# A change to a kernel

A Trainium2 kernel in Tile for eight cores. Each change is traced through the code before it is run; then its result is given, and at the end why.

## The inputs

From the reference program:

~~~python
D_MODEL = 1024
BATCH = 1
SEQ = 512
DEPTH = 1
CTX_LEN = 256
GRID_W = 64
CHUNK = 64
EPS = 1e-6
RET_HEADS = 4
RET_DK = 256
RET_DV = 512
RET_QK = RET_HEADS * RET_DK
RET_V = RET_HEADS * RET_DV
ROPE_THETA = 10000.0
ROPE_FREQS = RET_DK // 4
SSD_INNER = 2 * D_MODEL
SSD_HEADDIM = 64
SSD_HEADS = SSD_INNER // SSD_HEADDIM
SSD_GROUPS = 8
SSD_HPG = SSD_HEADS // SSD_GROUPS
SSD_STATE = 128
SSD_BC = SSD_GROUPS * SSD_STATE
SSD_CONV_W = 5
SSD_CONV_DIM = SSD_INNER + 2 * SSD_BC
SSD_NORM_GROUP = SSD_INNER // SSD_GROUPS
N_BRANCH = 2
IN_SIZES = (RET_QK, RET_QK, RET_V, RET_V, SSD_INNER, SSD_CONV_DIM, 2 * SSD_HEADS, N_BRANCH * D_MODEL)
IN_OFFSETS = tuple(int(o) for o in np.cumsum(IN_SIZES)[:-1])
IN_DIM = int(sum(IN_SIZES))
kernel_name = 'hybrid_retention_ssd_dit_layer'
_first_inputs = setup_float32
~~~

The reference program's inputs, by name, type and shape, before any split over the cores:

~~~text
x: bfloat16 [1, 512, 1024]
c: bfloat16 [1, 1024]
ctx: bfloat16 [1, 256, 1024]
c_ctx: bfloat16 [1024]
w_mod: bfloat16 [1, 1024, 3072]
b_mod: bfloat16 [1, 3072]
norm_pre_w: bfloat16 [1, 1024]
norm_post_w: bfloat16 [1, 1024]
w_in: bfloat16 [1, 1024, 14400]
ret_decay: bfloat16 [1, 2, 4]
ret_gn_w: bfloat16 [1, 2048]
ssd_conv_w: bfloat16 [1, 5, 4096]
ssd_conv_b: bfloat16 [1, 4096]
ssd_dt_bias: bfloat16 [1, 2, 32]
ssd_a_log: bfloat16 [1, 2, 32]
ssd_D: bfloat16 [1, 32]
ssd_norm_w: bfloat16 [1, 2048]
w_ret_o: bfloat16 [1, 2048, 1024]
w_ssd_o: bfloat16 [1, 2048, 1024]
w_out: bfloat16 [1, 1024, 1024]
~~~

## The kernel

This version passes the check below. Lines that stand in the diff are not repeated here, as marked.

~~~python
import numpy as np
import ml_dtypes
import concourse.bass as bass
import concourse.tile as tile
from concourse import mybir
from concourse.kernels.custom_comms.mesh import (
    tile_mesh_allgather_device,
    tile_mesh_alltoall_device,
)
A8 = ("core_a", "core_b", "hbm")
GROUPS = [list(range(8))]
BF = mybir.dt.bfloat16
F32 = mybir.dt.float32
AF = mybir.ActivationFunctionType
ALU = mybir.AluOpType
# ... lines 16 to 23 stand in the diff
        "ssd_a_log": (None, None, A8),
        "ssd_D": (None, A8),
        "ssd_norm_w": (None, A8),
    }
def rope_tables():
    t = np.arange(512)
    inv = 10000.0 ** (-np.arange(64, dtype=np.float64) / 64)
    ang = np.concatenate(
        [np.outer(inv, t // 64), np.outer(inv, t % 64)], axis=0
    )
    return np.concatenate([np.cos(ang), np.sin(ang)], axis=1).astype(ml_dtypes.bfloat16)
def kernel(tc, ins, outs):
    nc = tc.nc
    V, S, G, T, SP = nc.vector, nc.scalar, nc.gpsimd, nc.tensor, nc.sync
    out = outs[0]
    rope_dram = nc.inline_tensor(rope_tables(), name="rope_table")
    pid = nc.partition_id()
    head = pid // 2
    with tc.sbuf_pool(name="sb", bufs=1) as sb, tc.psum_pool(
        name="ps", bufs=1
    ) as pp:
        def sbt(shape, dt, name, bufs=1, tag=None):
            return sb.tile(shape, dt, name=name, tag=tag or name, bufs=bufs)
        def pst(name, dt=F32, cols=512):
            return pp.tile([128, cols], dt, name=name, tag="pj", bufs=5)
        def psx(name, dt=F32, cols=512):
            return pp.tile([128, cols], dt, name=name, tag="px", bufs=3)
        loads = {}
        def gate(load, *after):
# ... lines 53 to 81 stand in the diff
        mlt = sbt([128, 128], F32, "mlt")
# ... lines 83 to 88 stand in the diff
        ident = sbt([128, 128], BF, "ident")
# ... lines 90 to 95 stand in the diff
        sel(mle, ALU.is_ge, -1)
        mgtb = sbt([128, 128], BF, "mgtb")
        mltb = sbt([128, 128], BF, "mltb")
        mleb = sbt([128, 128], BF, "mleb")
        mgeb = sbt([128, 128], BF, "mgeb")
        for o, i in ((mgtb, mgt), (mltb, mlt), (mleb, mle), (mgeb, mge)):
            V.tensor_copy(o[:], i[:])
        half = sbt([128, 128], F32, "half")
        G.memset(half[:], 0.0)
# ... lines 105 to 201 stand in the diff
        V.tensor_copy(cwx[:, 384:512], cwb[:, bass.ds(pid * 128 + 3072, 128)])
        pr2 = psx("pr2", BF, 64)
        for ct in range(4):
            T.transpose(pr2[:, 6 * ct : 6 * ct + 6], cwx[:, 128 * ct : 128 * ct + 128], ident[0:6, 0:6])
        v2 = sbt([128, 4, 6], F32, "v2")
        V.tensor_copy(v2[:].rearrange("p a b -> p (a b)"), pr2[:, 0:24])
        dgw = sbt([128, 20, 128], BF, "dgw", tag="xw")
        for ct in range(4):
            G.tensor_tensor(dgw[:, 5 * ct : 5 * ct + 5, :], ident[:].unsqueeze(1).to_broadcast([128, 5, 128]), v2[:, ct, 0:5].unsqueeze(2).to_broadcast([128, 5, 128]), ALU.mult)
        bcf = sbt([128, 22], F32, "bcf")
        V.tensor_copy(bcf[:], bcb[:])
        dgD = sbt([128, 4, 128], BF, "dgD")
        for h in range(4):
            V.tensor_scalar(dgD[:, h, :], ident[:], bcf[:, 16 + h : 17 + h], None, ALU.mult)
        negA = sbt([128, 8], F32, "negA")
        S.activation(negA[:], bcf[:, 8:16], AF.Exp)
        V.tensor_copy(wv[:, :, 256:260], wdt[:, :, bass.ds(pid * 4, 4)])
        V.tensor_copy(wv[:, :, 260:264], wdt[:, :, bass.ds(pid * 4 + 32, 4)])
        act = []
        for ct in range(4):
            raw = sbt([128, 516], BF, f"raw{ct}", 2, tag="raw")
            G.memset(raw[:, 0:2], 0.0)
            G.memset(raw[:, 514:516], 0.0)
            p = pst("pxl")
            for k in range(8):
                T.matmul(p[:], wx[:, k, 128 * ct : 128 * ct + 128], hl[:, k, :], start=(k == 0), stop=(k == 7))
            S.copy(raw[:, 2:514], p[:])
            nt = 512
            if ct < 3:
                rawc = sbt([128, 260], BF, f"rawc{ct}", 2, tag="rawc")
                G.memset(rawc[:, 0:2], 0.0)
                G.memset(rawc[:, 258:260], 0.0)
                pc = pst("pxc", F32, 256)
                for k in range(8):
                    T.matmul(pc[:], wx[:, k, 128 * ct : 128 * ct + 128], hc[:, k, :], start=(k == 0), stop=(k == 7))
                S.copy(rawc[:, 2:258], pc[:])
                nt = 768
            a = sbt([128, nt], BF, f"act{ct}")
            act.append(a)
            q = psx("pcv")
            for k in range(5):
                T.matmul(q[:], dgw[:, 5 * ct + k, :], raw[:, k : k + 512], start=(k == 0), stop=(k == 4))
            S.activation(a[:, nt - 512 : nt], q[:], AF.Silu, bias=v2[:, ct, 5:6])
            if ct < 3:
                q = psx("pcvc", F32, 256)
                for k in range(5):
                    T.matmul(q[:], dgw[:, 5 * ct + k, :], rawc[:, k : k + 256], start=(k == 0), stop=(k == 4))
                S.activation(a[:, 0:256], q[:], AF.Silu, bias=v2[:, ct, 5:6])
        xs0, xs1, bT, cT = act
        vt = sbt([128, 6, 256], BF, "vt")
        dtr = sbt([128, 6, 8], F32, "dtr")
        for t in range(6):
            p = pst("pv", F32, 264)
            for k in range(8):
                lh = hc[:, k, 128 * t : 128 * t + 128] if t < 2 else hl[:, k, 128 * (t - 2) : 128 * (t - 2) + 128]
                T.matmul(p[:], lh, wv[:, k, :], start=(k == 0), stop=(k == 7))
            S.copy(vt[:, t, :], p[:, 0:256])
            V.tensor_tensor(dtr[:, t, :], p[:, 256:264], bcf[:, 0:8], ALU.add)
        dtf = dtr[:].rearrange("p a b -> p (a b)")
        sp1 = sbt([128, 48], F32, "sp1")
        S.activation(sp1[:], dtf, AF.Abs)
        S.activation(sp1[:], sp1[:], AF.Exp, scale=-1.0)
        S.activation(sp1[:], sp1[:], AF.Ln, bias=1.0)
        dt = sbt([128, 6, 8], F32, "dt")
        V.scalar_tensor_tensor(dt[:].rearrange("p a b -> p (a b)"), dtf, 0.0, sp1[:], ALU.max, ALU.add)
        av = sbt([128, 6, 8], F32, "av")
        V.scalar_tensor_tensor(av[:], dt[:], -1.0, negA[:].unsqueeze(1).to_broadcast([128, 6, 8]), ALU.mult, ALU.mult)
        pcs = psx("pcs", F32, 144)
        T.matmul(pcs[:, 0:24], mgt[:], av[:, :, 0:4], start=True, stop=True)
        T.matmul(pcs[:, 24:48], mlt[:], av[:, :, 4:8], start=True, stop=True)
        T.matmul(pcs[:, 48:72], mle[:], av[:, :, 0:4], start=True, stop=True)
        T.matmul(pcs[:, 72:96], mge[:], av[:, :, 4:8], start=True, stop=True)
        T.matmul(pcs[:, 96:144], onesf[:], av[:].rearrange("p a b -> p (a b)"), start=True, stop=True)
        ee = sbt([128, 144], F32, "ee")
        S.activation(ee[:], pcs[:], AF.Exp)
        wfb = sbt([128, 6, 2, 4], F32, "wfb")
        eev = ee[:, 0:48].rearrange("p (d c h) -> p c d h", d=2, c=6)
        V.tensor_tensor(wfb[:], eev, dt[:].rearrange("p c (d h) -> p c d h", d=2), ALU.mult)
        eiv = ee[:, 48:96].rearrange("p (d c h) -> p c d h", d=2, c=6)
        etot = ee[:, 96:144].rearrange("p (c d h) -> p c d h", c=6, d=2)
        cos, sin = rope[:, 0:512], rope[:, 512:1024]
        def perm(w, nm):
# ... lines 284 to 290 stand in the diff
        perms = {}
        def qk_lat(w, nm):
            wview = perm(w, nm)
            raws = []
            for b in range(2):
                p = pst("pqk")
                for k in range(8):
                    T.matmul(p[:], wview[b][:, k, :], hl[:, k, :], start=(k == 0), stop=(k == 7))
                r = sbt([128, 512], BF, f"{nm}raw{b}", tag=f"qkraw{b}")
                S.copy(r[:], p[:])
                raws.append(r)
            res = []
            for b in range(2):
                o = sbt([128, 512], BF, f"{nm}rot{b}")
                t1 = sbt([128, 512], BF, "ropet", 2)
                t2 = sbt([128, 512], BF, "ropet", 2)
                V.tensor_tensor(t1[:], raws[b][:], cos, ALU.mult)
                V.tensor_tensor(t2[:], raws[1 - b][:], sin, ALU.mult)
                V.tensor_tensor(o[:], t1[:], t2[:], ALU.subtract if b == 0 else ALU.add)
                res.append(o)
            return res
        kl = qk_lat(wk, "k")
        kcx = []
        for b in range(2):
            p = pst("pkc", F32, 256)
            for k in range(8):
                T.matmul(p[:], perms["k"][b][:, k, :], hc[:, k, :], start=(k == 0), stop=(k == 7))
            r = sbt([128, 256], BF, f"kcx{b}")
            S.copy(r[:], p[:])
            kcx.append(r)
        ql = qk_lat(wq, "q")
        ui = sbt([128, 896], F32, "ui")
        G.iota(ui[:], pattern=[[1, 896]], base=-384, channel_multiplier=-1, allow_small_or_imprecise_dtypes=True)
        lg = sbt([128, 2], F32, "lg")
        l1 = sbt([128, 2], F32, "l1")
        S.activation(l1[:], bcf[:, 20:22], AF.Abs)
        S.activation(l1[:], l1[:], AF.Exp, scale=-1.0)
        S.activation(l1[:], l1[:], AF.Ln, bias=1.0)
        V.scalar_tensor_tensor(lg[:], bcf[:, 20:22], 0.0, l1[:], ALU.min, ALU.subtract)
        nlb = sbt([128, 1], F32, "nlb")
        V.tensor_scalar(nlb[:], lg[:, 1:2], -1.0, None, ALU.mult)
        lnq = -float(np.log(16.0))
        bfc = sbt([128, 3], F32, "bfc")
        V.memset(bfc[:, 2:3], lnq)
        V.tensor_scalar(bfc[:, 0:1], lg[:, 0:1], 256.0, lnq, ALU.mult, ALU.add)
        V.tensor_scalar(bfc[:, 1:2], lg[:, 1:2], 512.0, lnq, ALU.mult, ALU.add)
        tu = sbt([128, 896], F32, "tu")
        tb = sbt([128, 896], F32, "tb")
        V.tensor_scalar(tu[:], ui[:], 0.0, lg[:, 0:1], ALU.max, ALU.mult)
        V.tensor_scalar(tb[:], ui[:], 0.0, nlb[:, 0:1], ALU.min, ALU.mult)
        V.tensor_tensor(tu[:], tu[:], tb[:], ALU.add)
        dl = sbt([128, 896], BF, "dl")
        S.activation(dl[:], tu[:], AF.Exp, bias=bfc[:, 2:3])
        df = sbt([128, 640], F32, "df", tag="tu")
        db = sbt([128, 640], F32, "db", tag="tb")
        S.activation(df[:], ui[:, 256:896], AF.Exp, bias=bfc[:, 0:1], scale=lg[:, 0:1])
        S.activation(db[:], ui[:, 256:896], AF.Exp, bias=bfc[:, 1:2], scale=nlb[:, 0:1])
        dc = sbt([128, 640], BF, "dc")
        V.tensor_tensor(dc[:], df[:], db[:], ALU.add)
        pr = sbt([128, 6, 512], BF, "pr")
        for j in range(6):
            p = psx("psc")
            for b in range(2):
                lh = kcx[b][:, 128 * j : 128 * j + 128] if j < 2 else kl[b][:, 128 * (j - 2) : 128 * (j - 2) + 128]
                T.matmul(p[:], lh, ql[b][:], start=(b == 0), stop=(b == 1))
            if j < 2:
                o = 128 - 128 * j
                dec = dc[:, o : o + 512]
            else:
                o = 384 - 128 * (j - 2)
                dec = dl[:, o : o + 512]
            V.tensor_tensor(pr[:, j, :], p[:], dec, ALU.mult)
        xst = sbt([128, 6, 256], BF, "xst")
        bt = sbt([128, 6, 128], BF, "bt")
        for c in range(6):
            p = psx("ptr", BF, 384)
            T.transpose(p[:, 0:128], xs0[:, 128 * c : 128 * c + 128], ident[:])
            T.transpose(p[:, 128:256], xs1[:, 128 * c : 128 * c + 128], ident[:])
            T.transpose(p[:, 256:384], bT[:, 128 * c : 128 * c + 128], ident[:])
            S.copy(xst[:, c, :], p[:, 0:256])
            V.tensor_copy(bt[:, c, :], p[:, 256:384])
        xw = sbt([128, 6, 2, 256], BF, "xw")
        for c in range(6):
            V.tensor_tensor(
                xw[:, c].rearrange("p d (h e) -> p d h e", h=4),
                xst[:, c, :].rearrange("p (h e) -> p h e", h=4).unsqueeze(1).to_broadcast([128, 2, 4, 64]),
                wfb[:, c].unsqueeze(3).to_broadcast([128, 2, 4, 64]),
                ALU.mult,
            )
        st = sbt([128, 4, 2, 256], BF, "st")
        def contr(c, d):
            p = psx("pct", F32, 256)
            T.matmul(p[:], bt[:, c, :], xw[:, c, d, :], start=True, stop=True)
            return p
        def bch(c, d):
            return etot[:, c, d].unsqueeze(2).to_broadcast([128, 4, 64])
        def hv(ap):
            return ap.rearrange("p (h e) -> p h e", h=4)
        s0 = sbt([128, 2, 256], BF, "s0")
        for d in range(2):
            first, second = (0, 1) if d == 0 else (1, 0)
            p = contr(first, d)
            V.tensor_copy(s0[:, d, :], p[:])
            order = [2, 3, 4, 5] if d == 0 else [5, 4, 3, 2]
            prev = s0[:, d, :]
            steps = [second] + order[:3]
            for c, tgt in zip(steps, order):
                p = contr(c, d)
                tm = sbt([128, 256], BF, "stm", 4)
                V.tensor_tensor(hv(tm[:]), hv(prev), bch(c, d), ALU.mult)
                V.tensor_tensor(st[:, tgt - 2, d, :], tm[:], p[:], ALU.add)
                prev = st[:, tgt - 2, d, :]
        pS = psx("pS")
        for c in range(4):
            T.matmul(pS[:, 128 * c : 128 * c + 128], bT[:, 256 + 128 * c : 384 + 128 * c], cT[:, 128 * c : 128 * c + 128], start=True, stop=True)
        ssc = sbt([128, 4, 128], BF, "ssc")
        S.copy(ssc[:].rearrange("p c i -> p (c i)"), pS[:])
        ddt = sbt([128, 6, 4], F32, "ddt")
        V.tensor_tensor(ddt[:], dt[:, :, 0:4], dt[:, :, 4:8], ALU.subtract)
        pin = [sbt([128, 2, 4, 128], BF, f"pin{i}", tag=f"kperm{i}") for i in range(2)]
        for c in range(4):
            cc = c + 2
            rf = sbt([128, 4, 128], BF, "rf", 2)
            rb = sbt([128, 4, 128], BF, "rb", 2)
            G.tensor_tensor(rf[:], mleb[:].unsqueeze(1).to_broadcast([128, 4, 128]), av[:, cc, 0:4].unsqueeze(2).to_broadcast([128, 4, 128]), ALU.mult)
            G.tensor_tensor(rb[:], mgeb[:].unsqueeze(1).to_broadcast([128, 4, 128]), av[:, cc, 4:8].unsqueeze(2).to_broadcast([128, 4, 128]), ALU.mult)
            p = psx("pseg")
            T.matmul(p[:], mgtb[:], rf[:].rearrange("p h i -> p (h i)"), start=True, stop=False)
            T.matmul(p[:], mltb[:], rb[:].rearrange("p h i -> p (h i)"), start=False, stop=True)
            le = sbt([128, 4, 128], BF, "le", 2)
            S.activation(le[:].rearrange("p h i -> p (h i)"), p[:], AF.Exp)
            mm = sbt([128, 4, 128], BF, "mm", 2)
            for h in range(4):
# ... lines 424 to 429 stand in the diff
            for k in range(8):
                T.matmul(p[:], hl[:, k, 128 * t : 128 * t + 128], wzg[:, k, :], start=(k == 0), stop=(k == 7))
            S.activation(zg[:, t, :], p[:], AF.Silu)
        gsrc = sbt([128, 8, 2, 64], BF, "gsrc")
        grcv = sbt([128, 8, 128], BF, "grcv")
        for b in range(2):
            p = pst("pgt")
# ... lines 437 to 443 stand in the diff
            load(wro[i // 2][:, 2 * (i % 2) : 2 * (i % 2) + 2, :], wrov[:, 2 * i : 2 * i + 2, :])
        for i in range(4):
            load(wo[i // 2][:, 2 * (i % 2) : 2 * (i % 2) + 2, :], wov[:, 2 * i : 2 * i + 2, :])
        xres = sbt([128, 512], BF, "xres")
        for hf in range(2):
            load(xres[64 * hf : 64 * hf + 64, :], ins["x"][0][bass.ds(pid * 64, 64), 512 * hf : 512 * hf + 512])
        yz = sbt([128, 4, 256], BF, "yz", tag="tu")
        sq2 = sbt([128, 4], F32, "sq2")
        rs2 = sbt([128, 4], F32, "rs2")
        sj = sbt([128, 256], BF, "sj", 2)
        for c in range(4):
            p = psx("pin_")
            T.matmul(p[:], cT[:, 128 * c : 128 * c + 128], st[:, c].rearrange("p d f -> p (d f)"), start=True, stop=True)
            yi = sbt([128, 2, 256], BF, "yi", 2)
            V.tensor_tensor(
                yi[:].rearrange("p d (h e) -> p d h e", h=4),
                p[:].rearrange("p (d h e) -> p d h e", d=2, h=4),
                eiv[:, c + 2].unsqueeze(3).to_broadcast([128, 2, 4, 64]),
                ALU.mult,
            )
            py = psx("py", F32, 256)
            T.matmul(py[:], ident[:], yi[:, 0, :], start=True, stop=False)
            T.matmul(py[:], ident[:], yi[:, 1, :], start=False, stop=False)
            for h in range(4):
                hs = slice(64 * h, 64 * h + 64)
                T.matmul(py[:, hs], pin[c // 2][:, c % 2, h, :], xst[:, c + 2, hs], start=False, stop=False)
                T.matmul(py[:, hs], dgD[:, h, :], xst[:, c + 2, hs], start=False, stop=(h == 3))
            V.tensor_tensor(yz[:, c, :], py[:], zg[:, c, 0:256], ALU.mult)
            S.activation(sj[:], yz[:, c, :], AF.Square, accum_out=sq2[:, c : c + 1])
        V.tensor_scalar(sq2[:], sq2[:], 1.0 / 256, EPS, ALU.mult, ALU.add)
        G.tensor_tensor(rs2[:], sq2[:], negh[:, 0:4], ALU.pow)
        ssrc = sbt([128, 8, 2, 64], BF, "ssrc")
        srcv = sbt([128, 8, 128], BF, "srcv")
        rsrc = sbt([128, 8, 2, 64], BF, "rsrc")
        rrcv = sbt([128, 8, 128], BF, "rrcv", tag="qperm1")
        def transpose_out(y, dst, wcol):
            for kt in range(2):
# ... lines 481 to 503 stand in the diff
        var = sbt([128, 4], F32, "var")
        V.tensor_tensor(var[:], mom[:, 0:4], mom[:, 0:4], ALU.mult)
        V.scalar_tensor_tensor(var[:], mom[:, 4:8], EPS, var[:], ALU.add, ALU.subtract)
        rs3 = sbt([128, 4], F32, "rs3")
        G.tensor_tensor(rs3[:], var[:], negh[:, 0:4], ALU.pow)
        for i in range(4):
# ... lines 510 to 516 stand in the diff
            for ct in range(8):
                for k in range(16):
                    T.matmul(p[:, 64 * ct : 64 * ct + 64], w[k // 4][:, k % 4, 128 * ct : 128 * ct + 128], rcv[:, k // 2, 64 * (k % 2) : 64 * (k % 2) + 64], start=(k == 0), stop=(k == 15))
            o = sbt([128, 8, 64], BF, nm + "g")
            V.scalar_tensor_tensor(o[:], gv[:, :, b, :], 1.0, p[:].rearrange("p (c t) -> p c t", t=64), ALU.add, ALU.mult)
            return o
        os_ = oproj([wso[:, 4 * i : 4 * i + 4, :] for i in range(4)], srcv, 1, "pos")
        or_ = oproj(wro, rrcv, 0, "por")
# ... lines 525 to 531 stand in the diff
            T.matmul(pgw[64 * hf : 64 * hf + 64, 128 * (b % 4) : 128 * (b % 4) + 128], gw[:, b : b + 1].to_broadcast([128, 64]), ident[:], start=True, stop=True)
        gwb = sbt([128, 512], F32, "gwb", tag="qperm0")
        S.copy(gwb[:], pgw[:])
        po = pst("po")
        for ct in range(8):
            for hf in range(2):
                T.matmul(po[64 * hf : 64 * hf + 64, :], mg[:, ct, :], wo[ct // 4][:, ct % 4, 512 * hf : 512 * hf + 512], start=(ct == 0), stop=(ct == 7))
        so = sbt([128, 1], F32, "so")
        oj = sbt([128, 512], BF, "oj")
        S.activation(oj[:], po[:], AF.Square, accum_out=so[:])
        pss = psx("pss", F32, 2)
        T.matmul(pss[:, 0:1], half[:], so[:], start=True, stop=True)
        so2 = sbt([128, 1], F32, "so2")
        V.tensor_scalar(so2[:], pss[:, 0:1], 1.0 / 1024, 4 * EPS, ALU.mult, ALU.add)
        rs4 = sbt([128, 1], F32, "rs4")
        G.tensor_tensor(rs4[:], so2[:], negh[:, 0:1], ALU.pow)
        of = sbt([128, 512], F32, "of", tag="wgt")
        V.scalar_tensor_tensor(of[:], po[:], rs4[:, 0:1], gwb[:], ALU.mult, ALU.mult)
# ... lines 550 to 556 stand in the diff
~~~

## The check

Each version is built for the chip and then run in the instruction-level simulator with its race detector on. The run must end, and the outputs must be finite and agree with the reference within bounds. A version can fail by a data race, a semaphore race, a deadlock, NaN or inf, wrong values, a read of memory that it has not written, or a refusal by the build. The simulator fills memory that was never written with NaN and refuses most reads of bytes that still belong to an earlier tile. Tile gives a tile its slot at its first write; tiles of one tag take their slots in the order in which the code first writes them, while other ready work may be reordered; a deadlock over slots is found when the kernel is built.

## Change 1, to the kernel above

~~~diff
--- before.py
+++ after.py
@@ -16,8 +16,6 @@
 EPS = 1e-6
 def input_shard_spec():
     return {
-        "w_mod": (None, None, A8),
-        "b_mod": (None, A8),
         "ret_decay": (None, None, ("core_a", "core_b")),
         "ret_gn_w": (None, A8),
         "ssd_dt_bias": (None, None, A8),
@@ -53,29 +51,31 @@
             for a in after:
                 tc.add_manual_dep(load.ins, a.ins.name, mybir.DependencyInfo(mybir.DependencyClass.Sync, mybir.DependencyReason.DATA), reason="load order")
             return load
-        rows1 = sbt([39, 128], BF, "rows1")
-        wmod = sbt([128, 8, 384], BF, "wmod", tag="w2")
+        rowsa = sbt([16, 128], BF, "rowsa")
+        rowsb = sbt([11, 128], BF, "rowsb")
+        rowsc = sbt([12, 128], BF, "rowsc")
+        wmod = sbt([128, 2, 8, 128], BF, "wmod", tag="w2")
+        wmg = sbt([128, 8, 128], BF, "wmg", tag="qkraw0")
         xl = sbt([128, 4, 1024], BF, "xl", tag="w0")
         xc = sbt([128, 2, 1024], BF, "xc", tag="zg")
+        cwb = sbt([6, 4096], BF, "cwb", tag="w3")
+        bcb = sbt([128, 22], BF, "bcb")
+        wx = sbt([128, 8, 512], BF, "wx", tag="w1")
+        wv = sbt([128, 8, 264], BF, "wv")
+        wdt = sbt([128, 8, 64], BF, "wdt")
         xlv = ins["x"][0].rearrange("(a p) d -> p a d", p=128)
-        SP.dma_start(out=rows1[0:8, :], in_=ins["c"].rearrange("o (a p) -> (o a) p", p=128))
-        S.dma_start(out=wmod[:], in_=ins["w_mod"][0].rearrange("(k p) n -> p k n", p=128))
-        SP.dma_start(out=rows1[8:16, :], in_=ins["c_ctx"].rearrange("(a p) -> a p", p=128))
-        S.dma_start(out=xl[:, 0:2, :], in_=xlv[:, 0:2, :])
-        SP.dma_start(out=rows1[16:19, :], in_=ins["b_mod"].rearrange("o (a p) -> (o a) p", p=128))
-        S.dma_start(out=xl[:, 2:4, :], in_=xlv[:, 2:4, :])
-        SP.dma_start(out=rows1[19:27, :], in_=ins["norm_pre_w"].rearrange("o (a p) -> (o a) p", p=128))
-        SP.dma_start(out=rows1[27:35, :], in_=ins["norm_post_w"].rearrange("o (a p) -> (o a) p", p=128))
-        SP.dma_start(out=rows1[35:37, :], in_=ins["ret_gn_w"].rearrange("o (a p) -> (o a) p", p=128))
-        SP.dma_start(out=rows1[37:39, :], in_=ins["ssd_norm_w"].rearrange("o (a p) -> (o a) p", p=128))
-        cwb = sbt([6, 4096], BF, "cwb", tag="w3")
-        SP.dma_start(out=cwb[0:5, :], in_=ins["ssd_conv_w"][0])
-        SP.dma_start(out=cwb[5:6, :], in_=ins["ssd_conv_b"][:, :])
-        bcb = sbt([128, 22], BF, "bcb")
-        SP.dma_start(out=bcb[:, 0:8], in_=ins["ssd_dt_bias"].rearrange("o a b -> (o a b)").partition_broadcast(128))
-        SP.dma_start(out=bcb[:, 8:16], in_=ins["ssd_a_log"].rearrange("o a b -> (o a b)").partition_broadcast(128))
-        SP.dma_start(out=bcb[:, 16:20], in_=ins["ssd_D"].rearrange("o a -> (o a)").partition_broadcast(128))
-        SP.dma_start(out=bcb[:, 20:22], in_=ins["ret_decay"].rearrange("o a b -> (o a b)").partition_broadcast(128))
+        xcv = ins["ctx"][0].rearrange("(a p) d -> p a d", p=128)
+        wmv = ins["w_mod"][0].rearrange("(k p) n -> p k n", p=128)
+        bmv = ins["b_mod"].rearrange("o (b r p) -> r (o b) p", b=3, p=128)
+        win = ins["w_in"][0].rearrange("(k p) n -> p k n", p=128)
+        SP.dma_start(out=rowsa[0:8, :], in_=ins["c"].rearrange("o (a p) -> (o a) p", p=128))
+        wm1 = S.dma_start(out=wmod[:, 0], in_=wmv[:, :, bass.ds(pid * 128, 128)])
+        SP.dma_start(out=rowsa[8:16, :], in_=ins["c_ctx"].rearrange("(a p) -> a p", p=128))
+        wm2 = SP.dma_start(out=wmod[:, 1], in_=wmv[:, :, bass.ds(pid * 128 + 1024, 128)])
+        S.dma_start(out=xl[:, 0, :], in_=xlv[:, 0, :])
+        SP.dma_start(out=xl[:, 1, :], in_=xlv[:, 1, :])
+        S.dma_start(out=xl[:, 2, :], in_=xlv[:, 2, :])
+        SP.dma_start(out=xl[:, 3, :], in_=xlv[:, 3, :])
         onesf = sbt([128, 128], F32, "onesf")
         V.memset(onesf[:], 1.0)
         mgt = sbt([128, 128], F32, "mgt")
@@ -83,6 +83,8 @@
         mle = sbt([128, 128], F32, "mle")
         mge = sbt([128, 128], F32, "mge")
         idf = sbt([128, 128], F32, "idf")
+        warm = sbt([128, 1], F32, "warm")
+        S.activation(warm[:], onesf[:, 0:1], AF.Tanh)
         def sel(o, op, sign):
             G.affine_select(out=o[:], in_=onesf[:], pattern=[[-sign, 128]], compare_op=op, fill=0.0, base=0, channel_multiplier=sign)
         sel(idf, ALU.is_equal, 1)
@@ -90,6 +92,106 @@
         V.tensor_copy(ident[:], idf[:])
         negh = sbt([128, 8], F32, "negh")
         V.memset(negh[:], -0.5)
+        G.dma_start(out=rowsb[0:3, :], in_=bmv[bass.ds(pid, 1)].rearrange("r b p -> (r b) p"))
+        G.dma_start(out=rowsb[3:11, :], in_=ins["norm_pre_w"].rearrange("o (a p) -> (o a) p", p=128))
+        G.dma_start(out=cwb[0:5, :], in_=ins["ssd_conv_w"][0])
+        G.dma_start(out=cwb[5:6, :], in_=ins["ssd_conv_b"][:, :])
+        pr1 = psx("pr1", BF, 64)
+        T.transpose(pr1[:, 0:16], rowsa[:], ident[0:16, 0:16])
+        scb = sbt([128, 2, 8], BF, "scb")
+        th = sbt([128, 16], F32, "th")
+        S.activation(th[:], pr1[:, 0:16], AF.Tanh, scale=0.5)
+        V.scalar_tensor_tensor(scb[:].rearrange("p a b -> p (a b)"), th[:], 1.0, pr1[:, 0:16], ALU.add, ALU.mult)
+        pr1b = psx("pr1b", BF, 64)
+        T.transpose(pr1b[:, 0:11], rowsb[:], ident[0:11, 0:11])
+        v1b = sbt([128, 11], F32, "v1b")
+        V.tensor_copy(v1b[:], pr1b[:, 0:11])
+        pm = psx("pm", F32, 8)
+        for b in range(2):
+            for k in range(8):
+                T.matmul(pm[:, 2 * b : 2 * b + 2], wmod[:, b, k, :], scb[:, :, k], start=(k == 0), stop=(k == 7))
+        mods = sbt([128, 2, 2], F32, "mods")
+        V.scalar_tensor_tensor(mods[:], pm[:, 0:4].rearrange("p (a b) -> p a b", b=2), 0.5, v1b[:, 0:2].unsqueeze(2).to_broadcast([128, 2, 2]), ALU.mult, ALU.add)
+        modv = sbt([128, 8, 4], F32, "modv")
+        tile_mesh_allgather_device(tc, modv[:], mods[:].rearrange("p a b -> p (a b)"), "R p f -> S p R f", replica_groups=GROUPS, stream="mod")
+        lastsend = [tc.last_collective.last_trigger]
+        queue = []
+        def load(o, i, depth=2):
+            d = SP.dma_start(out=o, in_=i)
+            if len(queue) < depth:
+                gate(d, lastsend[0])
+            else:
+                gate(d, queue[-depth])
+            queue.append(d)
+        for t in range(2):
+            gate(SP.dma_start(out=xc[:, t, :], in_=xcv[:, t, :]), wm1, wm2)
+        load(wx[:, :, 0:128], win[:, :, bass.ds(pid * 256 + 8192, 128)], 4)
+        load(wx[:, :, 128:256], win[:, :, bass.ds(pid * 256 + 8320, 128)], 4)
+        load(wx[:, :, 256:384], win[:, :, bass.ds(pid * 128 + 10240, 128)], 4)
+        load(wx[:, :, 384:512], win[:, :, bass.ds(pid * 128 + 11264, 128)], 4)
+        SP.dma_start(out=bcb[:, 0:8], in_=ins["ssd_dt_bias"].rearrange("o a b -> (o a b)").partition_broadcast(128))
+        SP.dma_start(out=bcb[:, 8:16], in_=ins["ssd_a_log"].rearrange("o a b -> (o a b)").partition_broadcast(128))
+        load(wdt[:], win[:, :, 12288:12352], 4)
+        load(wv[:, :, 0:256], win[:, :, bass.ds(pid * 256 + 2048, 256)], 4)
+        SP.dma_start(out=bcb[:, 16:20], in_=ins["ssd_D"].rearrange("o a -> (o a)").partition_broadcast(128))
+        SP.dma_start(out=bcb[:, 20:22], in_=ins["ret_decay"].rearrange("o a b -> (o a b)").partition_broadcast(128))
+        wkq = sbt([128, 2, 8, 256], BF, "wkq", tag="w3")
+        wk, wq = wkq[:, 0], wkq[:, 1]
+        load(wk, win[:, :, bass.ds(head * 256 + 1024, 256)], 4)
+        load(wq, win[:, :, bass.ds(head * 256, 256)], 4)
+        rope = sbt([128, 1024], BF, "rope", tag="rsrc")
+        load(rope[:], rope_dram[:, :], 4)
+        wzg = sbt([128, 8, 512], BF, "wzg")
+        load(wzg[:, :, 0:256], win[:, :, bass.ds(pid * 256 + 6144, 256)], 4)
+        load(wzg[:, :, 256:512], win[:, :, bass.ds(pid * 256 + 4096, 256)], 4)
+        SP.dma_start(out=rowsc[0:8, :], in_=ins["norm_post_w"].rearrange("o (a p) -> (o a) p", p=128))
+        SP.dma_start(out=rowsc[8:10, :], in_=ins["ret_gn_w"].rearrange("o (a p) -> (o a) p", p=128))
+        SP.dma_start(out=rowsc[10:12, :], in_=ins["ssd_norm_w"].rearrange("o (a p) -> (o a) p", p=128))
+        load(wmg[:], wmv[:, :, bass.ds(pid * 128 + 2048, 128)], 4)
+        wgt = sbt([128, 8, 256], BF, "wgt")
+        load(wgt[:, :, 0:128], win[:, :, bass.ds(pid * 128 + 12352, 128)], 4)
+        load(wgt[:, :, 128:256], win[:, :, bass.ds(pid * 128 + 13376, 128)], 4)
+        wso = sbt([128, 16, 1024], BF, "wso")
+        wsov = ins["w_ssd_o"][0].rearrange("(k p) n -> p k n", p=128)
+        wrov = ins["w_ret_o"][0].rearrange("(k p) n -> p k n", p=128)
+        wov = ins["w_out"][0].rearrange("(k p) n -> p k n", p=128)
+        for i in range(8):
+            load(wso[:, 2 * i : 2 * i + 2, :], wsov[:, 2 * i : 2 * i + 2, :])
+        scl = sbt([128, 8, 2], F32, "scl")
+        ssq = sbt([128, 6], F32, "ssq")
+        sqj = sbt([128, 1024], BF, "sqj", tag="ssrc")
+        sqj2 = sbt([128, 1024], BF, "sqj2", tag="srcv")
+        rst = sbt([128, 6], F32, "rst")
+        diag = sbt([128, 6, 128], BF, "diag")
+        hl = sbt([128, 8, 512], BF, "hl")
+        hc = sbt([128, 8, 256], BF, "hc")
+        def rows_norm(a):
+            for t in (a, a + 1):
+                src = xl[:, t, :] if t < 4 else xc[:, t - 4, :]
+                if t % 2 == 0:
+                    S.activation(sqj[:], src, AF.Square, accum_out=ssq[:, t : t + 1])
+                else:
+                    V.scalar_tensor_tensor(sqj2[:], src, 1.0, src, ALU.mult, ALU.mult, accum_out=ssq[:, t : t + 1])
+            V.tensor_scalar(ssq[:, a : a + 2], ssq[:, a : a + 2], 1.0 / 1024, EPS, ALU.mult, ALU.add)
+            G.tensor_tensor(rst[:, a : a + 2], ssq[:, a : a + 2], negh[:, a : a + 2], ALU.pow)
+            for t in (a, a + 1):
+                V.tensor_scalar(diag[:, t, :], ident[:], rst[:, t : t + 1], None, ALU.mult)
+        rows_norm(0)
+        rows_norm(2)
+        V.scalar_tensor_tensor(scl[:], modv[:, :, 2:4], 1.0, v1b[:, 3:11].unsqueeze(2).to_broadcast([128, 8, 2]), ALU.add, ALU.mult)
+        def hmake(d, dst, src, n, o, c):
+            p = pst("phl", F32, 128 * n)
+            for t in range(n):
+                T.matmul(p[:, 128 * t : 128 * t + 128], src[:, t, 128 * d : 128 * d + 128], diag[:, o + t, :], start=True, stop=True)
+            if d % 2 == 0:
+                V.tensor_scalar(dst[:, d, :], p[:], scl[:, d, c : c + 1], modv[:, d, c : c + 1], ALU.mult, ALU.add)
+            else:
+                S.activation(dst[:, d, :], p[:], AF.Identity, bias=modv[:, d, c : c + 1], scale=scl[:, d, c : c + 1])
+        for d in range(8):
+            hmake(d, hl, xl, 4, 0, 0)
+        rows_norm(4)
+        for d in range(8):
+            hmake(d, hc, xc, 2, 4, 1)
         sel(mgt, ALU.is_gt, 1)
         sel(mge, ALU.is_ge, 1)
         sel(mlt, ALU.is_gt, -1)
@@ -105,97 +207,6 @@
         for a in range(2):
             for b in range(2):
                 G.tensor_copy(half[64 * a : 64 * a + 64, 64 * b : 64 * b + 64], idf[64 * a : 64 * a + 64, 64 * a : 64 * a + 64])
-        pr1 = psx("pr1", BF, 64)
-        T.transpose(pr1[:, 0:39], rows1[:], ident[0:39, 0:39])
-        v1 = sbt([128, 39], F32, "v1")
-        V.tensor_copy(v1[:], pr1[:, 0:39])
-        scb = sbt([128, 2, 8], BF, "scb")
-        th = sbt([128, 16], F32, "th")
-        S.activation(th[:], v1[:, 0:16], AF.Tanh, scale=0.5)
-        V.scalar_tensor_tensor(th[:], th[:], 1.0, v1[:, 0:16], ALU.add, ALU.mult)
-        V.tensor_scalar(scb[:].rearrange("p a b -> p (a b)"), th[:], 0.5, None, ALU.mult)
-        pm = psx("pm", F32, 8)
-        for b in range(3):
-            for k in range(8):
-                T.matmul(pm[:, 2 * b : 2 * b + 2], wmod[:, k, 128 * b : 128 * b + 128], scb[:, :, k], start=(k == 0), stop=(k == 7))
-        mods = sbt([128, 3, 2], F32, "mods")
-        V.tensor_tensor(mods[:], pm[:, 0:6].rearrange("p (a b) -> p a b", b=2), v1[:, 16:19].unsqueeze(2).to_broadcast([128, 3, 2]), ALU.add)
-        moda = sbt([128, 8, 6], F32, "moda")
-        tile_mesh_allgather_device(tc, moda[:], mods[:].rearrange("p a b -> p (a b)"), "R p f -> S p R f", replica_groups=GROUPS)
-        lastsend = [tc.last_collective.last_trigger]
-        queue = []
-        def load(o, i, depth=2):
-            d = SP.dma_start(out=o, in_=i)
-            if len(queue) < depth:
-                gate(d, lastsend[0])
-            else:
-                gate(d, queue[-depth])
-            queue.append(d)
-        win = ins["w_in"][0].rearrange("(k p) n -> p k n", p=128)
-        wx = sbt([128, 8, 512], BF, "wx", tag="w1")
-        wv = sbt([128, 8, 264], BF, "wv")
-        wdt = sbt([128, 8, 64], BF, "wdt")
-        load(xc[:], ins["ctx"][0].rearrange("(a p) d -> p a d", p=128), 4)
-        load(wx[:, :, 0:256], win[:, :, bass.ds(pid * 256 + 8192, 256)], 4)
-        load(wx[:, :, 256:384], win[:, :, bass.ds(pid * 128 + 10240, 128)], 4)
-        load(wx[:, :, 384:512], win[:, :, bass.ds(pid * 128 + 11264, 128)], 4)
-        load(wdt[:], win[:, :, 12288:12352], 4)
-        load(wv[:, :, 0:256], win[:, :, bass.ds(pid * 256 + 2048, 256)], 4)
-        wkq = sbt([128, 2, 8, 256], BF, "wkq", tag="w3")
-        wk, wq = wkq[:, 0], wkq[:, 1]
-        load(wk, win[:, :, bass.ds(head * 256 + 1024, 256)], 4)
-        load(wq, win[:, :, bass.ds(head * 256, 256)], 4)
-        rope = sbt([128, 1024], BF, "rope", tag="rsrc")
-        load(rope[:], rope_dram[:, :], 4)
-        wzg = sbt([128, 8, 512], BF, "wzg")
-        load(wzg[:, :, 0:256], win[:, :, bass.ds(pid * 256 + 6144, 256)], 4)
-        load(wzg[:, :, 256:512], win[:, :, bass.ds(pid * 256 + 4096, 256)], 4)
-        wgt = sbt([128, 8, 256], BF, "wgt")
-        load(wgt[:, :, 0:128], win[:, :, bass.ds(pid * 128 + 12352, 128)], 4)
-        load(wgt[:, :, 128:256], win[:, :, bass.ds(pid * 128 + 13376, 128)], 4)
-        wso = sbt([128, 16, 1024], BF, "wso")
-        wsov = ins["w_ssd_o"][0].rearrange("(k p) n -> p k n", p=128)
-        wrov = ins["w_ret_o"][0].rearrange("(k p) n -> p k n", p=128)
-        wov = ins["w_out"][0].rearrange("(k p) n -> p k n", p=128)
-        for i in range(8):
-            load(wso[:, 2 * i : 2 * i + 2, :], wsov[:, 2 * i : 2 * i + 2, :])
-        modv = moda[:].rearrange("p r (b c) -> p (r b) c", c=2)
-        scl = sbt([128, 8, 2], F32, "scl")
-        V.scalar_tensor_tensor(scl[:], modv[:, 8:16, :], 1.0, v1[:, 19:27].unsqueeze(2).to_broadcast([128, 8, 2]), ALU.add, ALU.mult)
-        ssq = sbt([128, 6], F32, "ssq")
-        sqj = sbt([128, 1024], BF, "sqj", tag="ssrc")
-        sqj2 = sbt([128, 1024], BF, "sqj2", tag="srcv")
-        rst = sbt([128, 6], F32, "rst")
-        for t in range(6):
-            src = xl[:, t, :] if t < 4 else xc[:, t - 4, :]
-            if t % 2 == 0:
-                S.activation(sqj[:], src, AF.Square, accum_out=ssq[:, t : t + 1])
-            else:
-                V.scalar_tensor_tensor(sqj2[:], src, 1.0, src, ALU.mult, ALU.mult, accum_out=ssq[:, t : t + 1])
-        for a, b in ((0, 4), (4, 6)):
-            V.tensor_scalar(ssq[:, a:b], ssq[:, a:b], 1.0 / 1024, EPS, ALU.mult, ALU.add)
-            G.tensor_tensor(rst[:, a:b], ssq[:, a:b], negh[:, a:b], ALU.pow)
-        diag = sbt([128, 6, 128], BF, "diag")
-        for t in range(6):
-            V.tensor_scalar(diag[:, t, :], ident[:], rst[:, t : t + 1], None, ALU.mult)
-        hl = sbt([128, 8, 512], BF, "hl")
-        hc = sbt([128, 8, 256], BF, "hc")
-        for d in range(8):
-            p = pst("phl")
-            for t in range(4):
-                T.matmul(p[:, 128 * t : 128 * t + 128], xl[:, t, 128 * d : 128 * d + 128], diag[:, t, :], start=True, stop=True)
-            if d % 2 == 0:
-                V.tensor_scalar(hl[:, d, :], p[:], scl[:, d, 0:1], modv[:, d, 0:1], ALU.mult, ALU.add)
-            else:
-                S.activation(hl[:, d, :], p[:], AF.Identity, bias=modv[:, d, 0:1], scale=scl[:, d, 0:1])
-        for d in range(8):
-            p = pst("phc", F32, 256)
-            for t in range(2):
-                T.matmul(p[:, 128 * t : 128 * t + 128], xc[:, t, 128 * d : 128 * d + 128], diag[:, 4 + t, :], start=True, stop=True)
-            if d % 2 == 0:
-                V.tensor_scalar(hc[:, d, :], p[:], scl[:, d, 1:2], modv[:, d, 1:2], ALU.mult, ALU.add)
-            else:
-                S.activation(hc[:, d, :], p[:], AF.Identity, bias=modv[:, d, 1:2], scale=scl[:, d, 1:2])
         cwx = sbt([6, 512], BF, "cwx")
         V.tensor_copy(cwx[:, 0:256], cwb[:, bass.ds(pid * 256, 256)])
         V.tensor_copy(cwx[:, 256:384], cwb[:, bass.ds(pid * 128 + 2048, 128)])
@@ -284,7 +295,7 @@
             res = []
             for b in range(2):
                 o = sbt([128, 8, 128], BF, f"{nm}perm{b}", tag=f"{nm}perm{b}")
-                G.tensor_copy(o[:].rearrange("p k (a f) -> p k a f", a=2), w.rearrange("p k (a b f) -> p k b a f", a=2, b=2)[:, :, b])
+                V.tensor_copy(o[:].rearrange("p k (a f) -> p k a f", a=2), w.rearrange("p k (a b f) -> p k b a f", a=2, b=2)[:, :, b])
                 res.append(o)
             perms[nm] = res
             return res
@@ -424,6 +435,15 @@
                 V.tensor_scalar(mm[:, h, :], mleb[:], ddt[:, cc, h : h + 1], dt[:, cc, 4 + h : 5 + h], ALU.mult, ALU.add)
             V.tensor_tensor(mm[:], mm[:], ssc[:, c, :].unsqueeze(1).to_broadcast([128, 4, 128]), ALU.mult)
             V.tensor_tensor(pin[c // 2][:, c % 2], mm[:], le[:], ALU.mult)
+        pr1c = psx("pr1c", BF, 64)
+        T.transpose(pr1c[:, 0:12], rowsc[:], ident[0:12, 0:12])
+        v1c = sbt([128, 12], F32, "v1c")
+        V.tensor_copy(v1c[:], pr1c[:, 0:12])
+        pmg = psx("pmg", F32, 8)
+        for k in range(8):
+            T.matmul(pmg[:, 0:1], wmg[:, k, :], scb[:, 0, k : k + 1], start=(k == 0), stop=(k == 7))
+        stt = sbt([128, 9], F32, "stt")
+        V.scalar_tensor_tensor(stt[:, 8:9], pmg[:, 0:1], 0.5, v1b[:, 2:3], ALU.mult, ALU.add)
         zg = sbt([128, 4, 512], BF, "zg")
         for t in range(4):
             p = pst("pzg")
@@ -437,7 +457,7 @@
             for k in range(8):
                 T.matmul(p[:], wgt[:, k, 128 * b : 128 * b + 128], hl[:, k, :], start=(k == 0), stop=(k == 7))
             S.activation(gsrc[:, :, b, :], p[:].rearrange("p (s t) -> p s t", t=64), AF.Tanh, scale=0.5)
-        tile_mesh_alltoall_device(tc, grcv[:], gsrc[:].rearrange("p s b t -> p s (b t)"), replica_groups=GROUPS)
+        tile_mesh_alltoall_device(tc, grcv[:], gsrc[:].rearrange("p s b t -> p s (b t)"), replica_groups=GROUPS, stream="gate")
         wro = [sbt([128, 4, 1024], BF, f"wro{i}", tag=f"w{i}") for i in range(4)]
         wo = [sbt([128, 4, 1024], BF, f"wo{i}", tag=("wzg", "hl")[i]) for i in range(2)]
         for i in range(8):
@@ -481,23 +501,22 @@
                 p = psx("pto", BF, 512)
                 for c in range(4):
                     T.transpose(p[:, 128 * c : 128 * c + 128], y[:, c, 128 * kt : 128 * kt + 128], ident[:])
-                V.tensor_scalar(dst[:, :, kt, :], p[:].rearrange("p (s t) -> p s t", t=64), v1[:, 35 + wcol + kt : 36 + wcol + kt], None, ALU.mult)
+                V.tensor_scalar(dst[:, :, kt, :], p[:].rearrange("p (s t) -> p s t", t=64), v1c[:, 8 + wcol + kt : 9 + wcol + kt], None, ALU.mult)
         for c in range(4):
             V.tensor_scalar(yz[:, c, :], yz[:, c, :], rs2[:, c : c + 1], None, ALU.mult)
         transpose_out(yz, ssrc, 2)
-        tile_mesh_alltoall_device(tc, srcv[:], ssrc[:].rearrange("p s b t -> p s (b t)"), replica_groups=GROUPS)
+        tile_mesh_alltoall_device(tc, srcv[:], ssrc[:].rearrange("p s b t -> p s (b t)"), replica_groups=GROUPS, stream="ssd")
         yr = sbt([128, 4, 256], BF, "yr", tag="tb")
-        stt = sbt([128, 8], F32, "stt")
         for i in range(4):
             p = psx("ppv", F32, 256)
             for j in range(6):
                 T.matmul(p[:], pr[:, j, 128 * i : 128 * i + 128], vt[:, j, :], start=(j == 0), stop=(j == 5))
             S.activation(yr[:, i, :], p[:], AF.Identity, accum_out=stt[:, i : i + 1])
             S.activation(sj[:], p[:], AF.Square, accum_out=stt[:, 4 + i : 5 + i])
-        sta = sbt([128, 8, 8], F32, "sta")
-        tile_mesh_allgather_device(tc, sta[:], stt[:], "R p f -> S p R f", replica_groups=GROUPS)
+        sta = sbt([128, 8, 9], F32, "sta")
+        tile_mesh_allgather_device(tc, sta[:], stt[:], "R p f -> S p R f", replica_groups=GROUPS, stream="stat")
         pst2 = sbt([128, 2, 8], F32, "pst2")
-        V.tensor_copy(pst2[:], sta[:, bass.ds(head * 2, 2), :])
+        V.tensor_copy(pst2[:], sta[:, bass.ds(head * 2, 2), 0:8])
         mom = sbt([128, 8], F32, "mom")
         V.tensor_tensor(mom[:], pst2[:, 0, :], pst2[:, 1, :], ALU.add)
         V.tensor_scalar(mom[:], mom[:], 1.0 / 512, None, ALU.mult)
@@ -510,7 +529,7 @@
             V.tensor_scalar(yr[:, i, :], yr[:, i, :], mom[:, i : i + 1], rs3[:, i : i + 1], ALU.subtract, ALU.mult)
             V.tensor_tensor(yr[:, i, :], yr[:, i, :], zg[:, i, 256:512], ALU.mult)
         transpose_out(yr, rsrc, 0)
-        tile_mesh_alltoall_device(tc, rrcv[:], rsrc[:].rearrange("p s b t -> p s (b t)"), replica_groups=GROUPS)
+        tile_mesh_alltoall_device(tc, rrcv[:], rsrc[:].rearrange("p s b t -> p s (b t)"), replica_groups=GROUPS, stream="ret")
         gv = grcv[:].rearrange("p r (b t) -> p r b t", b=2)
         def oproj(w, rcv, b, nm):
             p = pst(nm)
@@ -525,7 +544,7 @@
         mg = sbt([128, 8, 64], BF, "mg")
         V.tensor_tensor(mg[:], os_[:], or_[:], ALU.add)
         gw = sbt([128, 8], BF, "gw")
-        V.tensor_tensor(gw[:], modv[:, 16:24, 0], v1[:, 27:35], ALU.mult)
+        V.tensor_tensor(gw[:], sta[:, :, 8], v1c[:, 0:8], ALU.mult)
         pgw = psx("pgw")
         for b in range(8):
             hf = b // 4
@@ -550,7 +569,7 @@
         ob = sbt([128, 512], BF, "ob")
         V.tensor_tensor(ob[:], of[:], xres[:], ALU.add)
         oa = sbt([128, 8, 512], BF, "oa", tag="w0")
-        tile_mesh_allgather_device(tc, oa[:], ob[:], "R p f -> S p R f", replica_groups=GROUPS)
+        tile_mesh_allgather_device(tc, oa[:], ob[:], "R p f -> S p R f", replica_groups=GROUPS, stream="out")
         ov = out[0].rearrange("(r t) (h c) -> h t r c", t=64, h=2)
         SP.dma_start(out=ov[0], in_=oa[0:64])
         S.dma_start(out=ov[1], in_=oa[64:128])
~~~

### Trace

1. The diff, in order.
 - Spec: `w_mod` and `b_mod` lose their sharding.
 - Setup: `rows1` becomes `rowsa`, `rowsb` and `rowsc`. `wmod` becomes [128,2,8,128] on tag `w2`. A new `wmg` [128,8,128] is given tag `qkraw0`. `cwb`, `bcb`, `wx`, `wv` and `wdt` move up, and the DMAs are reissued.
 - `warm`: a Tanh on a [128,1] tile.
 - The modulation, loads, norms and `hmake` move earlier. `pr1b` joins the `px` tag, and the allgather carries 4 values a core.
 - The old modulation, load and norm block goes.
 - `perm`: GpSimd copy becomes a VectorE copy.
 - After the `pin` loop: `pr1c`, `pmg` (`px`) and `stt` widened to 9 columns.
 - Collectives gain stream names. Output gains use `v1c`, and `sta` is 9 wide.

2. Does each core still compute the right modulation columns? Before, core r held chunks 3r to 3r+2 of 24, and `modv` flattened `(r b)` so that 0:8 was shift, 8:16 scale and 16:24 gate. Now core `pid` reads columns `pid * 128`, `pid * 128 + 1024` and `pid * 128 + 2048`: chunks pid, 8+pid and 16+pid. For pid 0 these are 0, 8, 16; for pid 3, 3, 11, 19; for pid 7, 7, 15, 23. `bmv` is [8,3,128], so row `pid` gives the same three chunks, in `rowsb[0:3]`. The indices agree.

3. Is the lost factor 0.5 accounted for? `scb` now holds (tanh(x/2)+1)·x, twice SiLU. `mods` multiplies `pm[:, 0:4]` by 0.5 before the bias, and `stt[:, 8:9]` does the same with `pmg`. Both consumers carry the factor. `scl` uses `modv[:, :, 2:4]`, columns b=1 with c=0,1, and norm weights `v1b[:, 3:11]`, rows 3 to 10. These match.

4. Are the new PSUM operands legal? `V.scalar_tensor_tensor(scb..., th[:], 1.0, pr1[:, 0:16], ...)` has one PSUM tensor, and `mods` has only `pm`. The Trainium skill's PSUM page allows at most one PSUM tensor input to a VectorE instruction and allows 2-byte reads. `pr1b[:, 0:11]` is an odd transpose count; the same page says the half-word after the last element becomes zero, and that is column 11, which `V.tensor_copy(v1b[:], pr1b[:, 0:11])` does not read.

5. Are the moved rows written before use? `rowsa` 0:8 and 8:16 fill 16 rows. `rowsb` 0:3 and 3:11 fill 11. `rowsc` 0:8, 8:10 and 10:12 fill 12. The `v1c` gains: `8 + wcol + kt` gives 8, 9 for the retention branch and 10, 11 for the SSD branch, matching the order of the loads. `stt` columns 0:8 come from the accumulator outputs and column 8 from `pmg`; the full tile is written ahead of its allgather.

6. Do the shared tags still hand over? `cwb` on `w3` is followed by `wkq` on `w3`, whose load is written before the `cwx` copies that read `cwb`. Those copies need only `cwb` and the fresh `cwx` tile, so `cwb` is released without needing `wkq`. `wmod` on `w2` is read by `pm` matmuls and is followed by `wro[2]` much later. No cycle arises in either.

7. `wmg` on `qkraw0` is another such hand-over. `sbt` gives bufs=1 by default. The writers of that tag, in code order:
 - `load(wmg[:], wmv[:, :, bass.ds(pid * 128 + 2048, 128)], 4)`, in the early block;
 - `r = sbt([128, 512], BF, f"{nm}raw{b}", tag=f"qkraw{b}")` with b=0 for "k", written by `S.copy(r[:], p[:])`;
 - the same line with b=0 for "q".
 So the one slot goes to `wmg`, then `kraw0`, then `qraw0`.

8. When does `wmg` give the slot up? Its only readers are `T.matmul(pmg[:, 0:1], wmg[:, k, :], scb[:, 0, k : k + 1], ...)` for k=0 to 7, which stand after the `pin` loop. That is after `qk_lat(wk, "k")` and `qk_lat(wq, "q")` in the code. `kraw0` cannot be written until all eight matmuls are done.

9. Can the scheduler lift those eight matmuls ahead of `kraw0`? Their inputs, `wmg` and `scb`, are ready early, so data alone would allow it. Their output `pmg = psx("pmg", F32, 8)` is on tag `px`, with 3 slots, first written in code order. Ahead of it in `px` stand `pr1`, `pr1b`, `pm`, `pr2`, the `pcv`/`pcvc` tiles, `pcs`, then six `psc`, six `ptr`, the `pct` tiles, `pS`, four `pseg` and `pr1c`. `pmg` cannot be first written before the first `psc`.

10. What does `psc` need? `T.matmul(p[:], lh, ql[b][:], start=(b == 0), stop=(b == 1))`. `ql` comes from `qk_lat(wq, "q")`: `V.tensor_tensor(t1[:], raws[b][:], cos, ALU.mult)` reads `qraw0`, which needs the `qkraw0` slot after `kraw0`. Hence: `kraw0` waits for the release of `wmg`, that waits for the `pmg` matmuls, `pmg` waits its turn behind `psc`, and `psc` waits for `ql`, which waits for `qraw0` behind `kraw0`. The loop closes.

11. Is there a way out? The three `px` slots do not help, since `px` tiles are first written in code order; more than twenty tiles lie between the first `psc` and `pmg`. `qkraw0` has one slot. The order of first writes fixes `wmg` ahead of `kraw0`, because its load stands far above. Every edge follows from printed lines.

12. Remaining places, briefly. `V.tensor_copy` in `perm` is SBUF to SBUF with the same view. `warm` reads `onesf` after its memset. `hmake` writes 128·n columns, 512 or 256, inside one bank. `gw` reads `sta[:, :, 8]`, eight gate values, against `v1c[:, 0:8]`. The insides of the collectives with `stream=` are not printed.

13. Weighing: values, operands and coverage hold. The `qkraw0`/`px` cycle does not depend on timing and is met while the schedule is built, before any simulated access. The forecast is a slot deadlock, with `kraw0` unable to take the slot that `wmg` holds.

Verdict before the run: it deadlocks (chance of passing: 4 in 100).

### Result

The version deadlocked.

~~~text
concourse.bass_interp.DeadlockException: Deadlock detected!
Tile kraw0_613 (needed by I-614, InstTensorCopy from kernel.py::311) is waiting for a slot of tag 'qkraw0' of pool 'sb' (bufs=1); all of that tag's slots are held by wmg_111.
Tile rf_886 (needed by I-888, InstTensorTensor from kernel.py::426) is waiting for a slot of tag 'rf' (without tag= or offset=, a tile's tag is its name) of pool 'sb' (bufs=2); all of that tag's slots are held by rf_854, rf_870.
Tile rb_887 (needed by I-889, InstTensorTensor from kernel.py::427) is waiting for a slot of tag 'rb' (without tag= or offset=, a tile's tag is its name) of pool 'sb' (bufs=2); all of that tag's slots are held by rb_855, rb_871.
Tile mm_895 (needed by I-896, InstTensorScalarPtr from kernel.py::435) is waiting for a slot of tag 'mm' (without tag= or offset=, a tile's tag is its name) of pool 'sb' (bufs=2); all of that tag's slots are held by mm_863, mm_879.
Tile oa_1514 (needed by I-1517, InstRemoteDMABroadcastHostgenTriggerAnt from custom_comms/mesh.py::135) is waiting for a slot of tag 'w0' of pool 'sb' (bufs=1); all of that tag's slots are held by wro0_1003.
Tile qraw1_684 (needed by I-685, InstTensorCopy from kernel.py::311) is waiting for a slot of tag 'qkraw1' of pool 'sb' (bufs=1); all of that tag's slots are held by kraw1_624.
If the tiles on a line above must be live at the same time, raise bufs= for their tag or give some of them another tag.
Core 0, ins I-629, InstTensorTensor from kernel.py::318 deadlocked waiting for instruction I-614, InstTensorCopy from kernel.py::311 to complete in instruction I-629
Core 0, ins I-630, InstTensorTensor from kernel.py::319 deadlocked waiting for instruction I-629, InstTensorTensor from kernel.py::318 to start in instruction I-630
Core 0, ins I-631, InstTensorTensor from kernel.py::320 deadlocked waiting for instruction I-629, InstTensorTensor from kernel.py::318 to complete in instruction I-631
[cut]
~~~

## Trying a fix

Steps 7 to 11 found this: line one of the message, `kraw0_613` refused by `wmg_111`, is their cycle. `wmg` needs a 2 KiB slot whose next tenant follows the `pmg` matmuls; `gsrc` is one, and a tag of its own would cost space.

~~~diff
--- before.py
+++ after.py
@@ -56,5 +56,5 @@
         rowsc = sbt([12, 128], BF, "rowsc")
         wmod = sbt([128, 2, 8, 128], BF, "wmod", tag="w2")
-        wmg = sbt([128, 8, 128], BF, "wmg", tag="qkraw0")
+        wmg = sbt([128, 8, 128], BF, "wmg", tag="gsrc")
         xl = sbt([128, 4, 1024], BF, "xl", tag="w0")
         xc = sbt([128, 2, 1024], BF, "xc", tag="zg")
~~~

`kraw0` and `qraw0` now share their tag alone. `gsrc` waits for the eight `pmg` matmuls, and nothing ahead of `pmg` in `px` needs `gsrc`, so no new cycle forms. Both tiles take 2048 bytes per partition, and `qkraw0` falls back to 1024, so space shrinks. What remains is a fault hidden by the deadlock, in the regrouped loads or the named streams; the printed indices and factors hold. Chance of passing: 84 in 100.

The patched version passed the check.

The run confirms that the one tag change removes the deadlock and that the values pass; the patched version was not run on a chip. The patch cures the fault. It adds one order: `gsrc` must wait for the eight `pmg` matmuls. The try's "What remains is a fault hidden by the deadlock" named a risk; the check found no such fault. A tag of its own for `wmg` is another place to mend, untested for space. "line one of the message" is loose: `kraw0_613` stands under "Deadlock detected!", in the first line that names a tile.

## Why change 1 failed

The deciding rule is Tile's slot order, as the section on the check gives it: tiles of one tag are first written in code order, so other ready work may move but `pmg` may not pass `psc`. Before the change there was no `wmg`: the early `pm` matmuls computed the gate columns from `wmod` on `w2`, and `qkraw0` served only `kraw0` and `qraw0`.

On a chip. The build stops while the instructions are being ordered, so no program exists and nothing reaches a chip.

The trace in hindsight. The cause was reached correctly. Steps 7 to 10 decided it. The message confirms the first edge, `kraw0` waiting on `wmg`; the `px` edges rest on the code. Step 11's "more than twenty tiles lie between the first `psc` and `pmg`" holds on a recount: five further `psc`, six `ptr`, ten `pct`, one `pS`, four `pseg` and one `pr1c` make 27. The patched version shows that the remaining edits in steps 2 to 6 and 12 pass the simulator's check once `wmg` is off `qkraw0`; the collectives' insides remained a left-out part in step 12.

To carry over. When a change puts a tile on a shared tag, find its last reader and check whether that reader, through its inputs or through the first-write order of its output's tag, must come after work that needs the tile which is to take the same slot.
